# A change to a kernel

A Trainium2 kernel in raw Bass. Each change is traced through the code before it is run; then its result is given, and at the end why.

## The inputs

From the reference program:

~~~python
D_MODEL = 1024
BATCH = 1
SEQ = 512
DEPTH = 2
CHUNK = 64
ROPE_THETA = 10000.0
EPS = 1e-6
NEG = -1e30
N_BRANCH = 3
A_HEADS = 8
A_KV_HEADS = 2
A_HEAD_DIM = 64
A_WINDOW = 128
A_WIN_CHUNKS = A_WINDOW // CHUNK
A_WIDTH = A_HEADS * A_HEAD_DIM
A_KV_WIDTH = A_KV_HEADS * A_HEAD_DIM
B_HEADS = 4
B_KEY_DIM = 64
B_VAL_DIM = 128
B_GATE_RANK = 16
B_GATE_TAU = 16.0
B_KW = B_HEADS * B_KEY_DIM
B_WIDTH = B_HEADS * B_VAL_DIM
C_HEADS = 8
C_Q_RANK = 256
C_KV_RANK = 128
C_NOPE = 64
C_ROPE = 32
C_V = 64
C_WIDTH = C_HEADS * C_V
Q_BLOCK = 128
IN_SIZES = (
    A_WIDTH, A_KV_WIDTH, A_KV_WIDTH, A_WIDTH,
    B_KW, B_KW, B_WIDTH, B_GATE_RANK, B_WIDTH,
    C_Q_RANK, C_KV_RANK, C_ROPE, C_WIDTH,
    N_BRANCH * D_MODEL,
)
IN_WIDTH = sum(IN_SIZES)
kernel_name = "hybrid_swa_gla_mla_gated_merge"
_drawn_inputs = setup_inputs
def setup_inputs(seed: int = 0) -> dict:
    key = jax.random.key(seed)
    ks = jax.random.split(key, 18)
    f32 = jnp.float32
    def nrm(k, shape, scale):
        return jax.random.normal(k, shape, f32) * scale
    return {
        "x": nrm(ks[0], (BATCH, SEQ, D_MODEL), 1.0),
        "norm_g": 1.0 + nrm(ks[1], (DEPTH, D_MODEL), 0.02),
        "w_in": nrm(ks[2], (DEPTH, D_MODEL, IN_WIDTH), D_MODEL ** -0.5),
        "a_sinks": nrm(ks[3], (DEPTH, A_HEADS), 0.5),
        "w_oa": nrm(ks[4], (DEPTH, A_WIDTH, D_MODEL), A_WIDTH ** -0.5),
        "w_alpha": nrm(ks[5], (DEPTH, B_GATE_RANK, B_KW), B_GATE_RANK ** -0.5),
        "b_alpha": nrm(ks[6], (DEPTH, B_KW), 0.1),
        "b_head_g": 1.0 + nrm(ks[7], (DEPTH, B_VAL_DIM), 0.02),
        "w_ob": nrm(ks[8], (DEPTH, B_WIDTH, D_MODEL), B_WIDTH ** -0.5),
        "cq_g": 1.0 + nrm(ks[9], (DEPTH, C_Q_RANK), 0.02),
        "w_uq": nrm(ks[10], (DEPTH, C_Q_RANK, C_HEADS * (C_NOPE + C_ROPE)), C_Q_RANK ** -0.5),
        "ckv_g": 1.0 + nrm(ks[11], (DEPTH, C_KV_RANK), 0.02),
        "w_ukv": nrm(ks[12], (DEPTH, C_KV_RANK, C_HEADS * (C_NOPE + C_V)), C_KV_RANK ** -0.5),
        "w_oc": nrm(ks[13], (DEPTH, C_WIDTH, D_MODEL), C_WIDTH ** -0.5),
        "w_out": nrm(ks[14], (DEPTH, D_MODEL, D_MODEL), D_MODEL ** -0.5),
        "final_g": 1.0 + nrm(ks[15], (D_MODEL,), 0.02),
    }
def setup_inputs(seed=0):
    import zlib
    import numpy as np
    out = dict(_drawn_inputs(seed))
    spreads = {}
    factors = {'norm_g': 2.807,
     'a_sinks': 64.0,
     'b_alpha': 2.679,
     'b_head_g': 6.168,
     'cq_g': 8.0,
     'ckv_g': 8.0,
     'final_g': 8.214}
    for name, (base, spread) in spreads.items():
        noise = np.random.default_rng([zlib.crc32(name.encode()), seed]).standard_normal(out[name].shape)
        drawn = base * np.exp(spread * noise) if base else spread * noise
        out[name] = __import__('jax').numpy.asarray(drawn.astype(out[name].dtype))
    for name, factor in factors.items():
        out[name] = (out[name] * factor).astype(out[name].dtype)
    return out
~~~

## The kernel

This version passes the check below. Parts that the changes do not touch are left out, as marked.

~~~python
from contextlib import ExitStack
import numpy as np
import concourse.bass as bass
from concourse import mybir
F32 = mybir.dt.float32
F32R = mybir.dt.float32r
ALU = mybir.AluOpType
ACT = mybir.ActivationFunctionType
AX_X = mybir.AxisListType.X
DEPTH, D, S, CHUNK, P = 2, 1024, 512, 64, 128
EPS, NEG = 1e-6, -1e30
KT = D // P
TT = S // P
NC = S // CHUNK
A_HEADS, A_KV, A_DH = 8, 2, 64
GROUP = A_HEADS // A_KV
B_HEADS, B_DK, B_DV, B_RANK, B_TAU = 4, 64, 128, 16, 16.0
C_HEADS, C_QR, C_KVR, C_NOPE, C_ROPE, C_V = 8, 256, 128, 64, 32, 64
C_DH = C_NOPE + C_ROPE
A_SCALE, C_SCALE = A_DH ** -0.5, C_DH ** -0.5
BR = 512 // P
PX, PY = 0, 1
PQA = 2
PN1 = 6
PQB = 10
PCQ, PCKV = 12, 14
PN2 = 15
PG = [19, 35, 54]
PM = [23, 39, 58]
PO = [31, 50, 66]
PUKV, PUQ = 47, 48
PW = 70
PIECES = 78
RAW, HL = 3, 3
def outputs_of(p):
    if PN1 <= p < PN1 + 4 or PN2 <= p < PN2 + 4:
        return 0
    if any(o <= p < o + 4 for o in PO):
        return 2
    return {PUKV: 8, PUQ: 3, PUQ + 1: 3}.get(p, 1)
def first_output(p):
    return sum(outputs_of(q) for q in range(p))
def signals_before(p):
    return sum(max(outputs_of(q), 1) for q in range(p))
def make_schedule():
    todo = [("split_x", 0)]
    def piece(*ps):
        for p in ps:
            for q in range(4):
                todo.append(("quarter", 4 * p + q))
    def step(*names):
        for name, i in names:
            todo.append((name, i))
    piece(PX, PY)
    step(("rms", 0))
    piece(PQA)
    step(("rstd_nat", 0))
    piece(PQA + 1, PQA + 2)
    step(("gla_gate", 0))
# ... lines 60 to 87 left out
    def quarters(n):
        for _ in range(min(n, len(fill))):
            q = fill.pop(0)
            todo.append(("quarter", q))
            if q in silus:
                todo.append(("silu", silus[q]))
# ... lines 94 to 129 left out
SCHEDULE = make_schedule()
AUX = [s for s in SCHEDULE if s[0] in ("rms", "rstd_nat", "gla_gate", "gla_decay", "gla_end", "latent",
                                       "gla_norm", "turn_y")]
G_X, G_BH, G_CQ, G_CKV, SINKS = 0, 8, 9, 11, 12
PARAMS = 20
ONES, IDENT, LATER, MEMBER = 0, 128, 256, 384
CONSTS = 386
class Signal:
    def __init__(self, ctx, nc, name, per_layer, before=0):
        self.sem = ctx.enter_context(nc.semaphore(name))
        self.per_layer, self.before = per_layer, before
    def at(self, layer, n):
        assert n > 0 or self.before > 0, "a wait on a register's value needs it above zero"
        return layer * self.per_layer + (self.before + max(n, 0))
def build_hybrid_trunk(nc, x_t, pieces, params, alpha, tables, consts, final_g, out_t, k_rope_dram, q_rope_dram):
    with ExitStack() as ctx:
        def sb(name, shape, dt=F32):
            return ctx.enter_context(nc.sbuf_tensor(name, shape, dt))
        def sig(name, per_layer, before=0):
            return Signal(ctx, nc, name, per_layer, before)
        xt = sb("xt", [P, KT, S])
        act_hi = sb("act_hi", [P, KT, S], F32R)
        act_lo = sb("act_lo", [P, KT, S], F32R)
        raw = sb("raw", [P, RAW, 1024])
        w_hi = sb("w_hi", [P, HL, 1024], F32R)
        w_lo = sb("w_lo", [P, HL, 1024], F32R)
        gates = sb("gates", [P, 12, S])
# ... lines 157 to 164 left out
        rstd = sb("rstd", [P, S])
# ... lines 166 to 169 left out
        par_all = sb("par_all", [P, DEPTH, PARAMS])
        par = sb("par", [P, PARAMS])
        alpha_all = sb("alpha_all", [P, DEPTH, B_HEADS * B_DK])
        w_alpha = sb("w_alpha", [P, B_HEADS * B_DK])
        fin_g = sb("fin_g", [P, KT])
# ... lines 175 to 198 left out
        sq = [merged[:, 0, :], merged[:, 1, :]]
        sq_sum, ln_ms, ab1, second = merged[:, 2, :], merged[:, 3, :], merged[:, 4, :], merged[:, 5, :]
# ... lines 201 to 209 left out
        ring = [ctx.enter_context(nc.psum_tensor(f"ring{i}", [P, S], F32)) for i in range(3)]
        nat = [ctx.enter_context(nc.psum_tensor(f"nat{i}", [P, S], F32)) for i in range(4)]
        aux = ctx.enter_context(nc.psum_tensor("aux", [P, S], F32))
        turn_bank, o_bank = nat[2], nat[3]
        raw_loaded = [sig(f"raw_loaded{i}", 16 * PIECES // RAW) for i in range(RAW)]
        setup_loaded = sig("setup_loaded", 0)
        eps_set = sig("eps_set", 0)
        hi_split, lo_split = sig("hi_split", PIECES), sig("lo_split", PIECES)
        proj_done = sig("proj_done", signals_before(PIECES), 1)
        proj_free = sig("proj_free", first_output(PIECES), 1)
        par_set = sig("par_set", 2)
        x_hi, x_lo, x_sq, x_acc = sig("x_hi", KT), sig("x_lo", KT), sig("x_sq", KT), sig("x_acc", KT)
        aux_ready, aux_free = sig("aux_ready", len(AUX)), sig("aux_free", len(AUX), 1)
        n_norms = 3 + B_HEADS
        log_set, rough_set, newton = sig("log_set", n_norms), sig("rough_set", n_norms), sig("newton", 2 * n_norms)
        rstd_set = sig("rstd_set", 1)
# ... lines 226 to 249 left out
        sink_neg = sig("sink_neg", 1)
        merged_set = sig("merged_set", 2 * KT)
        merge_hi, merge_lo = sig("merge_hi", KT), sig("merge_lo", KT)
        out_scaled, out_sent = sig("out_scaled", 0), sig("out_sent", 0)
        def gate_index(p):
            for b in range(3):
                if PG[b] <= p < PG[b] + 4:
                    return b, p - PG[b]
                if PM[b] <= p < PM[b] + 8:
                    return b, 4 + p - PM[b]
            return None
        def attention_of(step):
            if step < TT * A_KV:
                return "a", step // A_KV, step % A_KV, step // A_KV
            c = step - TT * A_KV
            return "c", c // C_HEADS, c % C_HEADS, TT + c // C_HEADS
        block = ctx.enter_context(nc.Block())
        @block.sync
        def _(sp):
            for i in range(RAW):
                sp.dma_start(raw[:, i, :], pieces[i]).then_inc(raw_loaded[i].sem, 16)
            with sp.Fori(1, DEPTH * PIECES // RAW) as group:
                for i in range(RAW):
                    sp.wait_ge(lo_split.sem, group * RAW + (i - RAW + 1))
                    sp.dma_start(raw[:, i, :], pieces[group * RAW + i]).then_inc(raw_loaded[i].sem, 16)
            for j in range(KT):
                sp.wait_ge(out_scaled.sem, j + 1)
                sp.dma_start(out_t[:, j, :], gates[:, j, :]).then_inc(out_sent.sem, 16)
            sp.wait_ge(out_sent.sem, 16 * KT)
        @block.gpsimd
        def _(pool):
            with pool.Fori(0, DEPTH * PIECES // RAW) as group:
                for i in range(RAW):
                    pool.wait_ge(hi_split.sem, group * RAW + (i + 1))
                    nc.gpsimd.tensor_tensor(w_lo[:, i, :], raw[:, i, :], w_hi[:, i, :].bitcast(F32),
                                            ALU.subtract).then_inc(lo_split.sem, 1)
        @block.tensor
        def _(pe):
            def project(layer, quarter):
# ... lines 289 to 291 left out
                if part == 0:
                    pe.wait_ge(lo_split.sem, lo_split.at(layer, p + 1))
                natural = PN1 <= p < PN1 + 4 or PN2 <= p < PN2 + 4
                n_out = outputs_of(p)
# ... lines 296 to 307 left out
                for n in range(lo, hi):
# ... lines 309 to 347 left out
                    if p == PX:
                        pe.wait_ge(x_lo.sem, x_lo.at(layer, k + 1))
                    elif p == PW:
                        pe.wait_ge(merge_lo.sem, merge_lo.at(layer, k + 1))
# ... lines 352 to 356 left out
                        mm = pe.matmul(dst, stationary, moving, start=start and i == 0, stop=stop and i == 2)
                    if done:
                        mm.then_inc(proj_done.sem, 1)
            def aux_bank(layer, u):
                pe.wait_ge(aux_free.sem, aux_free.at(layer, u))
            pe.wait_ge(setup_loaded.sem, 16 * 7)
            pe.sem_inc(proj_done.sem, 1)
            with pe.Fori(0, DEPTH) as layer:
                u = 0
                for name, i in SCHEDULE:
                    if name == "quarter":
                        project(layer, i)
                        continue
                    if (name, i) == ("rms", 0):
                        aux_bank(layer, u)
                        pe.wait_ge(x_acc.sem, x_acc.at(layer, KT))
                        mm = pe.matmul(aux[:, :], ones, sq_sum, start=True, stop=True)
                    elif name == "rstd_nat":
                        aux_bank(layer, u)
                        pe.wait_ge(rstd_set.sem, rstd_set.at(layer, 1))
                        for t in range(TT):
                            mm = pe.transpose(aux[:, t * P:(t + 1) * P], rstd[:, t * P:(t + 1) * P], ident)
# ... lines 379 to 403 left out
                    elif name == "gla_state":
                        ready, n = (nat_free, 8) if i < 2 else (state_set, 4 * (i - 1))
                        value = pe.snap(ready.at(layer, n))
                        pe.lower_val(value)
                        pe.wait_ge(setup_loaded.sem, 16 * 7)
                        pe.wait_ge(ready.sem, value)
                        bank = nat[i % 2]
                        for c in range(2):
                            rows = slice(CHUNK * c, CHUNK * (c + 1))
                            bank = nat[2 * (i % 2) + c]
                            for h in range(B_HEADS):
                                half = slice(64 * (h % 2), 64 * (h % 2) + 64)
                                col = (h // 2) * P
                                mm = pe.matmul(bank[half, col:col + P], k_dec[rows, i, h * B_DK:(h + 1) * B_DK],
                                               v_b[rows, i, h * B_DV:(h + 1) * B_DV], start=True, stop=True)
                        mm.then_inc(state_in.sem, 1)
                    elif name == "gla_read":
                        if i == 0:
                            pe.wait_ge(state_set.sem, state_set.at(layer, 2 * NC))
                        half = slice(64 * (i % 2), 64 * (i % 2) + 64)
                        for c in range(NC):
                            cs = slice(CHUNK * c, CHUNK * (c + 1))
                            mm = pe.matmul(nat[i][:, cs], state[half, c, i // 2, :], q_b[half, i // 2, cs],
                                           start=True, stop=True)
                        mm.then_inc(read_done.sem, 1)
                    elif name == "gla_norm":
                        aux_bank(layer, u)
                        pe.wait_ge(read_sq.sem, read_sq.at(layer, i + 1))
                        mm = pe.matmul(aux[:, :], ones, o_sq[i % 2], start=True, stop=True)
                    elif name == "score_a":
                        qt, g = divmod(i, A_KV)
                        ready, n = (read_norm, B_HEADS) if i < 2 else (exp_done, i - 1)
                        value = pe.snap(ready.at(layer, n))
                        pe.lower_val(value)
                        pe.wait_ge(setup_loaded.sem, 16 * 7)
                        pe.wait_ge(ready.sem, value)
                        bank = nat[i % 2]
                        for hh in range(GROUP):
                            h = g * GROUP + hh
                            for c in range(2):
                                q0 = qt * P + c * CHUNK
                                k0, skip = (q0 - CHUNK, 0) if q0 else (0, CHUNK)
                                mm = pe.matmul(bank[c * 64:c * 64 + 64, hh * P + skip:(hh + 1) * P],
                                               q_a[:, h, q0:q0 + CHUNK],
                                               k_a[:, g, k0:q0 + CHUNK], start=True, stop=True)
                        mm.then_inc(scores_done.sem, 1)
                    elif name == "score_c":
                        qt, h = divmod(i, C_HEADS)
# ... lines 452 to 468 left out
                    elif name in ("value_a", "value_c"):
# ... lines 470 to 485 left out
                        else:
                            for b in range(qt + 1):
                                mm = pe.matmul(o_bank[:, h * C_V:(h + 1) * C_V], pt[:, b * P:(b + 1) * P],
                                               v_c[:, b, h * C_V:(h + 1) * C_V], start=b == 0, stop=b == qt)
                        mm.then_inc(value_done.sem, 1)
                    elif name == "turn_y":
                        aux_bank(layer, u)
# ... lines 493 to 495 left out
                    if (name, i) in AUX:
                        mm.then_inc(aux_ready.sem, 1)
                        u += 1
            pe.wait_ge(x_acc.sem, x_acc.at(DEPTH, KT))
            pe.wait_ge(aux_free.sem, aux_free.at(DEPTH, 0))
            pe.matmul(aux[:, :], ones, sq_sum, start=True, stop=True).then_inc(aux_ready.sem, 1)
        @block.scalar
        def _(act):
            def split_hi(layer, p):
                i = p % RAW
                act.wait_ge(raw_loaded[i].sem, raw_loaded[i].at(layer, 16 * (p // RAW + 1)))
                act.wait_ge(proj_done.sem, proj_done.at(layer, signals_before(p - HL + 1) if p >= HL else 0))
                nc.scalar.activation(w_hi[:, p % HL, :], raw[:, i, :], ACT.Copy).then_inc(hi_split.sem, 1)
            def rms_of(layer, u, place, dst, n, tmp):
                act.wait_ge(aux_ready.sem, aux_ready.at(layer, u + 1))
                nc.scalar.activation(tmp, aux[:, :], ACT.Ln, scale=1.0 / n, bias=eps[:, 0:1]).then_inc(log_set.sem, 1)
                act.wait_ge(log_set.sem, log_set.at(layer, place + 1))
                nc.scalar.activation(dst, tmp, ACT.Exp, scale=-0.5).then_inc(rough_set.sem, 1)
            def squares(layer):
                for j in range(KT):
                    if j >= 2:
                        act.wait_ge(x_acc.sem, x_acc.at(layer, j - 1))
                    nc.scalar.activation(sq[j % 2], xt[:, j, :], ACT.Square).then_inc(x_sq.sem, 1)
            act.dma_start(par_all[:, :, :], params).then_inc(setup_loaded.sem, 16)
            for j in range(2):
                half = slice(j * KT // 2, (j + 1) * KT // 2)
                act.dma_start(xt[:, half, :], x_t[:, half, :]).then_inc(setup_loaded.sem, 16)
            act.dma_start(con[:, :], consts).then_inc(setup_loaded.sem, 16)
            act.dma_start(alpha_all[96:96 + B_RANK + 1, :, :], alpha).then_inc(setup_loaded.sem, 16)
            act.dma_start(rope[:, :, :], tables).then_inc(setup_loaded.sem, 16)
            act.dma_start(fin_g[:, :], final_g).then_inc(setup_loaded.sem, 16)
            act.wait_ge(eps_set.sem, 1)
            act.wait_ge(setup_loaded.sem, 16 * 7)
            with act.Fori(0, DEPTH) as layer:
                u = 0
                for name, i in SCHEDULE:
                    if name == "split_x":
                        act.wait_ge(proj_free.sem, proj_free.at(layer, 0))
                        nc.scalar.activation(par[:, :], par_all[:, bass.ds(layer, 1), :].rearrange("p a n -> p (a n)"),
                                             ACT.Copy).then_inc(par_set.sem, 1)
                        nc.scalar.activation(w_alpha[96:96 + B_RANK + 1, :],
                                             alpha_all[96:96 + B_RANK + 1, bass.ds(layer, 1), :].rearrange(
                                                 "p a n -> p (a n)"), ACT.Copy).then_inc(par_set.sem, 1)
                        split_hi(layer, 0)
                        act.wait_ge(par_set.sem, par_set.at(layer, 1))
                        for j in range(KT):
                            nc.scalar.activation(act_hi[:, j, :], xt[:, j, :], ACT.Copy,
                                                 scale=par[:, G_X + j:G_X + j + 1]).then_inc(x_hi.sem, 1)
                            if j < HL - 1:
                                split_hi(layer, j + 1)
                        squares(layer)
                    elif name == "quarter" and i % 4 == 3:
                        p = i // 4
                        if p + HL < PIECES:
                            split_hi(layer, p + HL)
                        g = gate_index(p)
                        if g is not None:
                            b, j = g
                            act.wait_ge(proj_free.sem, proj_free.at(layer, first_output(p) + 1))
                            nc.scalar.activation(gates[:, j if j >= 4 else 8 + j, :], gates[:, j, :],
                                                 ACT.Tanh).then_inc(gate_tanh.sem, 1)
                        if p in (PCQ, PCQ + 1, PCKV):
                            n = p - PCQ
                            act.wait_ge(proj_free.sem, proj_free.at(layer, first_output(p) + 1))
                            if n == 2:
                                act.wait_ge(lat_acc.sem, lat_acc.at(layer, 1))
                            elif n == 0:
                                act.wait_ge(x_acc.sem, x_acc.at(layer, KT))
                            nc.scalar.activation(sq[n % 2], latent[:, n, :], ACT.Square).then_inc(lat_sq.sem, 1)
                        if p >= PO[2] and p < PO[2] + 4:
                            for o in range(2):
                                j = 2 * (p - PO[2]) + o
                                act.wait_ge(merged_set.sem, merged_set.at(layer, KT + j + 1))
                                nc.scalar.activation(act_hi[:, j, :], merged[:, j, :], ACT.Copy,
                                                     scale=0.5).then_inc(merge_hi.sem, 1)
                        if p == PUKV:
                            act.wait_ge(k_rope_saved.sem, k_rope_saved.at(layer, 32))
                            act.wait_ge(read_done.sem, read_done.at(layer, B_HEADS))
                            act.dma_start(k_c[C_NOPE:C_DH, :, :],
                                          k_rope_dram.unsqueeze(1).broadcast_to([C_ROPE, C_HEADS, S])
                                          ).then_inc(k_rope_placed.sem, 16)
                        if p == PUQ:
                            act.wait_ge(rope_out.sem, rope_out.at(layer, 24))
                            for half in range(2):
                                act.dma_start(q_rope_dram[half], work[:, 2 * half, :]).then_inc(q_rope_saved.sem, 16)
                            act.wait_ge(q_rope_saved.sem, q_rope_saved.at(layer, 32))
                            for half in range(2):
# ... lines 583 to 650 left out
                    elif name == "turn":
# ... lines 652 to 656 left out
                        nc.scalar.activation(prob_t[i % 2][:, 0:n], turn_bank[:, 0:n],
                                             ACT.Copy).then_inc(turn_out.sem, 1)
                    elif name == "turn_y":
                        act.wait_ge(y_pre_set.sem, y_pre_set.at(layer, BR + i + 1))
                        if i % TT == 0:
                            act.wait_ge(proj_done.sem, proj_done.at(layer, signals_before(PO[i // TT] + 4)))
                        ts = slice((i % TT) * P, (i % TT + 1) * P)
                        nc.scalar.activation(y_hi[:, :, ts], y_pre[:, :].rearrange("p (f n) -> p f n", f=BR),
                                             ACT.Copy).then_inc(y_hi_set.sem, 1)
                    if (name, i) in AUX:
                        u += 1
            act.wait_ge(proj_free.sem, proj_free.at(DEPTH, 0))
            squares(DEPTH)
            rms_of(DEPTH, 0, 0, rstd[:, :], D, ln_ms)
        @block.vector
        def _(dve):
            def add_squares(layer):
                for j in range(KT):
                    dve.wait_ge(x_sq.sem, x_sq.at(layer, j + 1))
                    if j == 0:
                        nc.vector.tensor_copy(sq_sum, sq[0]).then_inc(x_acc.sem, 1)
                    else:
                        dve.wait_ge(x_acc.sem, x_acc.at(layer, j))
                        nc.vector.tensor_tensor(sq_sum, sq_sum, sq[j % 2], ALU.add).then_inc(x_acc.sem, 1)
            def refine(layer, u, place, y, n):
                dve.wait_ge(rough_set.sem, rough_set.at(layer, place + 1))
                nc.vector.tensor_tensor(y_nat[:, :], y, y, ALU.mult).then_inc(newton.sem, 1)
                dve.wait_ge(newton.sem, newton.at(layer, 2 * place + 1))
                nc.vector.scalar_tensor_tensor(y_nat[:, :], aux[:, :], n * EPS, y_nat[:, :], ALU.add,
                                               ALU.mult).then_inc(aux_free.sem, 1)
                dve.wait_ge(aux_free.sem, aux_free.at(layer, u + 1))
                nc.vector.tensor_scalar(y_nat[:, :], y_nat[:, :], -0.5 / n, 1.5, ALU.mult,
                                        ALU.add).then_inc(newton.sem, 1)
                dve.wait_ge(newton.sem, newton.at(layer, 2 * place + 2))
                return nc.vector.tensor_tensor(y, y_nat[:, :], y, ALU.mult)
            def rotary_products(layer, before, first, second_half, cos, sin, rows, last_reader=None):
                if before:
                    dve.wait_ge(rope_out.sem, rope_out.at(layer, before))
                ops = [(0, first, cos), (1, second_half, sin), (2, second_half, cos), (3, first, sin)]
                for n, (slot, half, table) in enumerate(ops):
                    last = nc.vector.tensor_tensor(work[rows, slot, :], half, table, ALU.mult)
                    last.then_inc(rope_prod.sem, 1)
            def evacuated(layer, p, n=1):
                dve.wait_ge(proj_done.sem, proj_done.at(layer, signals_before(p) + n))
            nc.vector.memset(eps[:, :], EPS).then_inc(eps_set.sem, 1)
            dve.wait_ge(setup_loaded.sem, 16 * 7)
            for free in (proj_free, aux_free, y_nat_set):
                dve.sem_inc(free.sem, 1)
            with dve.Fori(0, DEPTH) as layer:
                u = 0
                for name, i in SCHEDULE:
                    if name == "split_x":
                        for j in range(KT):
                            dve.wait_ge(x_hi.sem, x_hi.at(layer, j + 1))
                            nc.vector.scalar_tensor_tensor(act_lo[:, j, :], xt[:, j, :], par[:, G_X + j:G_X + j + 1],
                                                           act_hi[:, j, :].bitcast(F32), ALU.mult,
                                                           ALU.subtract).then_inc(x_lo.sem, 1)
                        add_squares(layer)
                        nc.vector.tensor_scalar(neg_sink[:, :], par[:, SINKS:SINKS + A_HEADS], -1.0, None,
                                                ALU.mult).then_inc(sink_neg.sem, 1)
                        nc.vector.memset(ab1[96:128, :], 1.0).then_inc(ones_row.sem, 1)
                        nc.vector.memset(v_as[0:64, 0, :], 0.0).then_inc(v_cleared.sem, 1)
                    elif name == "rms":
                        refine(layer, u, 0, rstd[:, :], D).then_inc(rstd_set.sem, 1)
                        dve.wait_ge(rstd_set.sem, rstd_set.at(layer, 1))
                        nc.vector.tensor_tensor(cos_r, rope[:, 0, :], rstd[:, :], ALU.mult).then_inc(rope_scaled.sem, 1)
                        nc.vector.tensor_tensor(sin_r, rope[:, 1, :], rstd[:, :], ALU.mult).then_inc(rope_scaled.sem, 1)
                        dve.wait_ge(rope_scaled.sem, rope_scaled.at(layer, 2))
                        evacuated(layer, PY)
                        rx, ry = ring[first_output(PX) % 3], ring[first_output(PY) % 3]
                        rotary_products(layer, 0, rx[0:64, :], ry[0:64, :], cos_r[0:64, :], sin_r[0:64, :], slice(0, 64))
                        dve.wait_ge(ones_row.sem, ones_row.at(layer, 1))
                        nc.vector.tensor_tensor(ab1[64:112, :], rx[64:112, :], rstd[64:112, :],
                                                ALU.mult).then_inc(proj_free.sem, 1)
                        nc.vector.tensor_tensor(second[64:80, :], ry[64:80, :], rstd[64:80, :],
                                                ALU.mult).then_inc(proj_free.sem, 1)
                        dve.wait_ge(proj_free.sem, proj_free.at(layer, 2))
                        for g in range(A_KV):
                            rows = slice(32 * g, 32 * g + 32)
# ... lines 736 to 869 left out
                    elif name == "quarter" and i % 4 == 3:
# ... lines 871 to 955 left out
                        elif p in (PUQ, PUQ + 1):
# ... lines 957 to 970 left out
                            for o in ((2,) if p == PUQ else (0, 1, 2)):
# ... lines 972 to 974 left out
                                nc.vector.tensor_copy(q_c[0:64, h, :], r[0:64, :])
                                nc.vector.tensor_copy(q_c[0:64, h + 1, :], r[64:128, :]).then_inc(proj_free.sem, 1)
                        elif p >= PW:
                            evacuated(layer, p)
                            nc.vector.tensor_tensor(xt[:, p - PW, :], xt[:, p - PW, :], res,
                                                    ALU.add).then_inc(proj_free.sem, 1)
                    if (name, i) in AUX:
                        u += 1
            add_squares(DEPTH)
            refine(DEPTH, 0, 0, rstd[:, :], D).then_inc(rstd_set.sem, 1)
            dve.wait_ge(rstd_set.sem, rstd_set.at(DEPTH, 1))
            for j in range(KT):
                nc.vector.scalar_tensor_tensor(gates[:, j, :], xt[:, j, :], fin_g[:, j:j + 1], rstd[:, :], ALU.mult,
                                               ALU.mult).then_inc(out_scaled.sem, 1)
def pack_pieces(w_in, w_oa, w_ob, w_oc, w_uq, w_ukv, w_out):
    off = dict(zip(("qa", "ka", "va", "ga", "qb", "kb", "vb", "ab", "gb", "cq", "ckv", "kr", "gc", "mg"),
                   np.cumsum([0, 512, 128, 128, 512, 256, 256, 512, 16, 512, 256, 128, 32, 512])))
    out = np.zeros((DEPTH, PIECES, P, 1024), w_in.dtype)
    def put(layer, p, w, cols, tiles=None):
        w = w[:, cols].reshape(-1, P, len(cols))
        w = w if tiles is None else w[tiles]
        out[layer, p, :, :w.shape[0] * w.shape[2]] = w.transpose(1, 0, 2).reshape(P, -1)
    for l in range(DEPTH):
        w = w_in[l]
        for p, half in ((PX, 0), (PY, 1)):
            ka = [off["ka"] + 64 * g + 32 * half + r for g in range(A_KV) for r in range(32)]
            kr = [off["kr"] + 16 * half + r for r in range(16)]
            tile = out[l, p].reshape(P, KT, P)
            src = w.reshape(KT, P, -1).transpose(1, 0, 2)
            tile[:, :, 0:64] = src[:, :, ka]
            tile[:, :, 64:80] = src[:, :, kr]
            if half == 0:
                tile[:, :, 96:112] = src[:, :, off["ab"]:off["ab"] + B_RANK]
        for n in range(2):
            for half in range(2):
                put(l, PQA + 2 * n + half, w, [off["qa"] + 64 * (4 * n + h) + 32 * half + r
                                               for h in range(4) for r in range(32)])
        for n in range(4):
            put(l, PN1 + n, w, [*range(off["kb"], off["kb"] + 256), *range(off["va"], off["va"] + 128)],
                slice(2 * n, 2 * n + 2))
            put(l, PN2 + n, w, list(range(off["vb"], off["vb"] + 512)), slice(2 * n, 2 * n + 2))
        for n in range(2):
            put(l, PQB + n, w, list(range(off["qb"] + P * n, off["qb"] + P * n + P)))
            put(l, PCQ + n, w, list(range(off["cq"] + P * n, off["cq"] + P * n + P)))
        put(l, PCKV, w, list(range(off["ckv"], off["ckv"] + P)))
        for b, (gate, branch, wo) in enumerate((("gb", 1, w_ob), ("ga", 0, w_oa), ("gc", 2, w_oc))):
            for n in range(4):
                put(l, PG[b] + n, w, list(range(off[gate] + P * n, off[gate] + P * n + P)))
                put(l, PO[b] + n, wo[l], list(range(256 * n, 256 * n + 256)))
            for n in range(8):
                c = off["mg"] + D * branch + P * n
                put(l, PM[b] + n, w, list(range(c, c + P)))
        kv = C_NOPE + C_V
        put(l, PUKV, w_ukv[l], [kv * h + C_NOPE + r for h in range(C_HEADS) for r in range(C_V)]
            and [kv * h + r for h in range(C_HEADS) for r in range(C_NOPE)]
            + [kv * h + C_NOPE + r for h in range(C_HEADS) for r in range(C_V)])
        first = [C_DH * h + C_NOPE + r for h in range(C_HEADS) for r in range(16)]
        nope = [C_DH * h + r for h in range(C_HEADS) for r in range(C_NOPE)]
        put(l, PUQ, w_uq[l], first + [c + 16 for c in first] + nope[0:P])
        put(l, PUQ + 1, w_uq[l], nope[P:])
        for n in range(KT):
            put(l, PW + n, w_out[l], list(range(P * n, P * n + P)))
    return out.reshape(DEPTH * PIECES, P, 1024)
def rotary_tables():
    out = np.zeros((P, 4, S), np.float32)
    pos = np.arange(S, dtype=np.float32)
    for n, dim in enumerate((A_DH, C_ROPE)):
        inv = (10000.0 ** (-np.arange(0, dim, 2) / dim)).astype(np.float32)
        ang = (inv[:, None] * pos[None, :]).astype(np.float32)
        reps = P // len(inv)
        out[:, 2 * n] = np.tile(np.cos(ang), (reps, 1))
        out[:, 2 * n + 1] = np.tile(np.sin(ang), (reps, 1))
    return out
def constant_table():
    t = np.arange(P)
    same = t[:, None] // CHUNK == t[None, :] // CHUNK
    out = np.zeros((P, CONSTS), np.float32)
    out[:, ONES:ONES + P] = 1.0
    out[:, IDENT:IDENT + P] = np.eye(P)
    out[:, LATER:LATER + P] = (same & (t[:, None] > t[None, :])) / B_TAU
    out[:, MEMBER:MEMBER + 2] = (t[:, None] // CHUNK == np.arange(2)[None, :]) / B_TAU
    return out
def kernel(x, norm_g, w_in, a_sinks, w_oa, w_alpha, b_alpha, b_head_g, w_ob, cq_g, w_uq, ckv_g, w_ukv, w_oc, w_out,
# ... lines 1058 to 1063 left out
    params = np.zeros((P, DEPTH, PARAMS), x.dtype)
# ... lines 1065 to 1080 left out
    aps = [nc.dram_tensor(name, a.shape, mybir.dt.from_np(a.dtype), kind="ExternalInput").ap()
           for name, a in arrays.items()]
    out_t = nc.dram_tensor("out_t", (P, KT, S), F32, kind="ExternalOutput").ap()
    k_rope_dram = nc.dram_tensor("k_rope_dram", (C_ROPE, S), F32, kind="Internal").ap()
    q_rope_dram = nc.dram_tensor("q_rope_dram", (2, P, S), F32, kind="Internal").ap()
# ... lines 1086 to 1090 left out
~~~

## The check

Each version is built for the chip and then run in the instruction-level simulator with its race detector on. The run must end, and the outputs must be finite and agree with the reference within bounds. A version can fail by a data race, a semaphore race, a deadlock, NaN or inf, wrong values, a read of memory that it has not written, or a refusal by the build. The simulator fills memory that was never written with NaN and refuses most reads of bytes that still belong to an earlier tile.

## Change 1, to the kernel above

~~~diff
--- before.py
+++ after.py
@@ -51,8 +51,10 @@
     def step(*names):
         for name, i in names:
             todo.append((name, i))
-    piece(PX, PY)
+    piece(PX)
     step(("rms", 0))
+    piece(PY)
+    step(("rope_k", 0))
     piece(PQA)
     step(("rstd_nat", 0))
     piece(PQA + 1, PQA + 2)
@@ -140,7 +142,7 @@
         self.per_layer, self.before = per_layer, before
     def at(self, layer, n):
         assert n > 0 or self.before > 0, "a wait on a register's value needs it above zero"
-        return layer * self.per_layer + (self.before + max(n, 0))
+        return layer * self.per_layer + (self.before + max(n, 1 - self.before))
 def build_hybrid_trunk(nc, x_t, pieces, params, alpha, tables, consts, final_g, out_t, k_rope_dram, q_rope_dram):
     with ExitStack() as ctx:
         def sb(name, shape, dt=F32):
@@ -212,13 +214,16 @@
         aux = ctx.enter_context(nc.psum_tensor("aux", [P, S], F32))
         turn_bank, o_bank = nat[2], nat[3]
         raw_loaded = [sig(f"raw_loaded{i}", 16 * PIECES // RAW) for i in range(RAW)]
-        setup_loaded = sig("setup_loaded", 0)
+        par_loaded, setup_loaded = sig("par_loaded", 0), sig("setup_loaded", 0)
+        x_loaded = [sig(f"x_loaded{i}", 0) for i in range(KT // 2)]
         eps_set = sig("eps_set", 0)
         hi_split, lo_split = sig("hi_split", PIECES), sig("lo_split", PIECES)
-        proj_done = sig("proj_done", signals_before(PIECES), 1)
-        proj_free = sig("proj_free", first_output(PIECES), 1)
+        proj_done = sig("proj_done", signals_before(PIECES), HL + 1)
+        proj_free = sig("proj_free", first_output(PIECES), KT)
         par_set = sig("par_set", 2)
-        x_hi, x_lo, x_sq, x_acc = sig("x_hi", KT), sig("x_lo", KT), sig("x_sq", KT), sig("x_acc", KT)
+        x_hi, x_lo = sig("x_hi", KT), sig("x_lo", KT)
+        x_sq, x_acc, pool_sq = sig("x_sq", KT), sig("x_acc", KT, KT - 1), sig("pool_sq", 0)
+        act_used = sig("act_used", 3, 3)
         aux_ready, aux_free = sig("aux_ready", len(AUX)), sig("aux_free", len(AUX), 1)
         n_norms = 3 + B_HEADS
         log_set, rough_set, newton = sig("log_set", n_norms), sig("rough_set", n_norms), sig("newton", 2 * n_norms)
@@ -250,7 +255,9 @@
         sink_neg = sig("sink_neg", 1)
         merged_set = sig("merged_set", 2 * KT)
         merge_hi, merge_lo = sig("merge_hi", KT), sig("merge_lo", KT)
-        out_scaled, out_sent = sig("out_scaled", 0), sig("out_sent", 0)
+        gained, scaled_dve, scaled_pool = sig("gained", 0), sig("scaled_dve", 0), sig("scaled_pool", 0)
+        out_sent = [sig("out_sent_sp", 0), sig("out_sent_act", 0)]
+        DVE_TILES = 3
         def gate_index(p):
             for b in range(3):
                 if PG[b] <= p < PG[b] + 4:
@@ -263,6 +270,7 @@
                 return "a", step // A_KV, step % A_KV, step // A_KV
             c = step - TT * A_KV
             return "c", c // C_HEADS, c % C_HEADS, TT + c // C_HEADS
+        SETUP = 16 * 4
         block = ctx.enter_context(nc.Block())
         @block.sync
         def _(sp):
@@ -272,17 +280,36 @@
                 for i in range(RAW):
                     sp.wait_ge(lo_split.sem, group * RAW + (i - RAW + 1))
                     sp.dma_start(raw[:, i, :], pieces[group * RAW + i]).then_inc(raw_loaded[i].sem, 16)
-            for j in range(KT):
-                sp.wait_ge(out_scaled.sem, j + 1)
-                sp.dma_start(out_t[:, j, :], gates[:, j, :]).then_inc(out_sent.sem, 16)
-            sp.wait_ge(out_sent.sem, 16 * KT)
+            for j in range(DVE_TILES):
+                sp.wait_ge(scaled_dve.sem, j + 1)
+                sp.dma_start(out_t[:, j, :], gates[:, j, :]).then_inc(out_sent[0].sem, 16)
+            sp.wait_ge(out_sent[0].sem, 16 * DVE_TILES)
+            sp.wait_ge(out_sent[1].sem, 16 * (KT - DVE_TILES))
         @block.gpsimd
         def _(pool):
-            with pool.Fori(0, DEPTH * PIECES // RAW) as group:
+            def low_part(i, count):
+                pool.wait_ge(hi_split.sem, count)
+                nc.gpsimd.tensor_tensor(w_lo[:, i, :], raw[:, i, :], w_hi[:, i, :].bitcast(F32),
+                                        ALU.subtract).then_inc(lo_split.sem, 1)
+            for j in range(KT - 1):
+                pool.wait_ge(x_loaded[j // 2].sem, 16)
+                if j == 0:
+                    nc.gpsimd.tensor_tensor(sq_sum, xt[:, 0, :], xt[:, 0, :], ALU.mult).then_inc(x_acc.sem, 1)
+                else:
+                    if j > 1:
+                        pool.wait_ge(x_acc.sem, j)
+                    nc.gpsimd.tensor_tensor(ab1, xt[:, j, :], xt[:, j, :], ALU.mult).then_inc(pool_sq.sem, 1)
+                    pool.wait_ge(pool_sq.sem, j)
+                    nc.gpsimd.tensor_tensor(sq_sum, sq_sum, ab1, ALU.add).then_inc(x_acc.sem, 1)
+                if j in (0, 3, 6):
+                    low_part(j // 3, j // 3 + 1)
+            with pool.Fori(1, DEPTH * PIECES // RAW) as group:
                 for i in range(RAW):
-                    pool.wait_ge(hi_split.sem, group * RAW + (i + 1))
-                    nc.gpsimd.tensor_tensor(w_lo[:, i, :], raw[:, i, :], w_hi[:, i, :].bitcast(F32),
-                                            ALU.subtract).then_inc(lo_split.sem, 1)
+                    low_part(i, group * RAW + (i + 1))
+            pool.wait_ge(rstd_set.sem, rstd_set.at(DEPTH, 1))
+            for j in range(DVE_TILES, KT):
+                pool.wait_ge(gained.sem, j + 1)
+                nc.gpsimd.tensor_tensor(gates[:, j, :], gates[:, j, :], rstd[:, :], ALU.mult).then_inc(scaled_pool.sem, 1)
         @block.tensor
         def _(pe):
             def project(layer, quarter):
@@ -357,10 +384,12 @@
                         mm = pe.matmul(dst, stationary, moving, start=start and i == 0, stop=stop and i == 2)
                     if done:
                         mm.then_inc(proj_done.sem, 1)
+                if p == PIECES - 1 and part < 3:
+                    mm.then_inc(act_used.sem, 1)
             def aux_bank(layer, u):
                 pe.wait_ge(aux_free.sem, aux_free.at(layer, u))
-            pe.wait_ge(setup_loaded.sem, 16 * 7)
-            pe.sem_inc(proj_done.sem, 1)
+            pe.sem_inc(proj_done.sem, proj_done.before)
+            pe.sem_inc(act_used.sem, act_used.before)
             with pe.Fori(0, DEPTH) as layer:
                 u = 0
                 for name, i in SCHEDULE:
@@ -369,7 +398,8 @@
                         continue
                     if (name, i) == ("rms", 0):
                         aux_bank(layer, u)
-                        pe.wait_ge(x_acc.sem, x_acc.at(layer, KT))
+                        pe.wait_ge(setup_loaded.sem, SETUP)
+                        pe.wait_ge(x_acc.sem, x_acc.at(layer, 1))
                         mm = pe.matmul(aux[:, :], ones, sq_sum, start=True, stop=True)
                     elif name == "rstd_nat":
                         aux_bank(layer, u)
@@ -405,7 +435,7 @@
                         ready, n = (nat_free, 8) if i < 2 else (state_set, 4 * (i - 1))
                         value = pe.snap(ready.at(layer, n))
                         pe.lower_val(value)
-                        pe.wait_ge(setup_loaded.sem, 16 * 7)
+                        pe.wait_ge(setup_loaded.sem, SETUP)
                         pe.wait_ge(ready.sem, value)
                         bank = nat[i % 2]
                         for c in range(2):
@@ -435,7 +465,7 @@
                         ready, n = (read_norm, B_HEADS) if i < 2 else (exp_done, i - 1)
                         value = pe.snap(ready.at(layer, n))
                         pe.lower_val(value)
-                        pe.wait_ge(setup_loaded.sem, 16 * 7)
+                        pe.wait_ge(setup_loaded.sem, SETUP)
                         pe.wait_ge(ready.sem, value)
                         bank = nat[i % 2]
                         for hh in range(GROUP):
@@ -496,7 +526,7 @@
                     if (name, i) in AUX:
                         mm.then_inc(aux_ready.sem, 1)
                         u += 1
-            pe.wait_ge(x_acc.sem, x_acc.at(DEPTH, KT))
+            pe.wait_ge(x_acc.sem, x_acc.at(DEPTH, 1))
             pe.wait_ge(aux_free.sem, aux_free.at(DEPTH, 0))
             pe.matmul(aux[:, :], ones, sq_sum, start=True, stop=True).then_inc(aux_ready.sem, 1)
         @block.scalar
@@ -511,39 +541,40 @@
                 nc.scalar.activation(tmp, aux[:, :], ACT.Ln, scale=1.0 / n, bias=eps[:, 0:1]).then_inc(log_set.sem, 1)
                 act.wait_ge(log_set.sem, log_set.at(layer, place + 1))
                 nc.scalar.activation(dst, tmp, ACT.Exp, scale=-0.5).then_inc(rough_set.sem, 1)
-            def squares(layer):
-                for j in range(KT):
-                    if j >= 2:
-                        act.wait_ge(x_acc.sem, x_acc.at(layer, j - 1))
-                    nc.scalar.activation(sq[j % 2], xt[:, j, :], ACT.Square).then_inc(x_sq.sem, 1)
-            act.dma_start(par_all[:, :, :], params).then_inc(setup_loaded.sem, 16)
-            for j in range(2):
-                half = slice(j * KT // 2, (j + 1) * KT // 2)
-                act.dma_start(xt[:, half, :], x_t[:, half, :]).then_inc(setup_loaded.sem, 16)
+            def square(layer, n):
+                act.wait_ge(x_acc.sem, x_acc.at(layer, n - 2))
+                nc.scalar.activation(sq[n % 2], xt[:, (n - 2) % KT, :], ACT.Square).then_inc(x_sq.sem, 1)
+            act.dma_start(par_all[:, :, :], params).then_inc(par_loaded.sem, 16)
+            for j in range(KT // 2):
+                act.dma_start(xt[:, 2 * j:2 * j + 2, :], x_t[:, 2 * j:2 * j + 2, :]).then_inc(x_loaded[j].sem, 16)
             act.dma_start(con[:, :], consts).then_inc(setup_loaded.sem, 16)
             act.dma_start(alpha_all[96:96 + B_RANK + 1, :, :], alpha).then_inc(setup_loaded.sem, 16)
             act.dma_start(rope[:, :, :], tables).then_inc(setup_loaded.sem, 16)
             act.dma_start(fin_g[:, :], final_g).then_inc(setup_loaded.sem, 16)
-            act.wait_ge(eps_set.sem, 1)
-            act.wait_ge(setup_loaded.sem, 16 * 7)
+            act.wait_ge(par_loaded.sem, 16)
             with act.Fori(0, DEPTH) as layer:
                 u = 0
                 for name, i in SCHEDULE:
                     if name == "split_x":
-                        act.wait_ge(proj_free.sem, proj_free.at(layer, 0))
+                        split_hi(layer, 0)
                         nc.scalar.activation(par[:, :], par_all[:, bass.ds(layer, 1), :].rearrange("p a n -> p (a n)"),
                                              ACT.Copy).then_inc(par_set.sem, 1)
+                        act.wait_ge(par_set.sem, par_set.at(layer, 1))
+                        for j in range(KT):
+                            act.wait_ge(x_loaded[j // 2].sem, 16)
+                            act.wait_ge(proj_free.sem, proj_free.at(layer, j + 1 - KT))
+                            if j < 6:
+                                act.wait_ge(act_used.sem, act_used.at(layer, j // 2 - 2))
+                            nc.scalar.activation(act_hi[:, j, :], xt[:, j, :], ACT.Copy,
+                                                 scale=par[:, G_X + j:G_X + j + 1]).then_inc(x_hi.sem, 1)
+                            if j == 2:
+                                split_hi(layer, 1)
+                        square(layer, 1)
+                        split_hi(layer, 2)
+                        act.wait_ge(setup_loaded.sem, SETUP)
                         nc.scalar.activation(w_alpha[96:96 + B_RANK + 1, :],
                                              alpha_all[96:96 + B_RANK + 1, bass.ds(layer, 1), :].rearrange(
                                                  "p a n -> p (a n)"), ACT.Copy).then_inc(par_set.sem, 1)
-                        split_hi(layer, 0)
-                        act.wait_ge(par_set.sem, par_set.at(layer, 1))
-                        for j in range(KT):
-                            nc.scalar.activation(act_hi[:, j, :], xt[:, j, :], ACT.Copy,
-                                                 scale=par[:, G_X + j:G_X + j + 1]).then_inc(x_hi.sem, 1)
-                            if j < HL - 1:
-                                split_hi(layer, j + 1)
-                        squares(layer)
                     elif name == "quarter" and i % 4 == 3:
                         p = i // 4
                         if p + HL < PIECES:
@@ -560,7 +591,7 @@
                             if n == 2:
                                 act.wait_ge(lat_acc.sem, lat_acc.at(layer, 1))
                             elif n == 0:
-                                act.wait_ge(x_acc.sem, x_acc.at(layer, KT))
+                                act.wait_ge(x_acc.sem, x_acc.at(layer, 1))
                             nc.scalar.activation(sq[n % 2], latent[:, n, :], ACT.Square).then_inc(lat_sq.sem, 1)
                         if p >= PO[2] and p < PO[2] + 4:
                             for o in range(2):
@@ -568,6 +599,8 @@
                                 act.wait_ge(merged_set.sem, merged_set.at(layer, KT + j + 1))
                                 nc.scalar.activation(act_hi[:, j, :], merged[:, j, :], ACT.Copy,
                                                      scale=0.5).then_inc(merge_hi.sem, 1)
+                        if p > PW:
+                            square(layer, p - PW + 1)
                         if p == PUKV:
                             act.wait_ge(k_rope_saved.sem, k_rope_saved.at(layer, 32))
                             act.wait_ge(read_done.sem, read_done.at(layer, B_HEADS))
@@ -665,19 +698,25 @@
                                              ACT.Copy).then_inc(y_hi_set.sem, 1)
                     if (name, i) in AUX:
                         u += 1
-            act.wait_ge(proj_free.sem, proj_free.at(DEPTH, 0))
-            squares(DEPTH)
+            for j in range(KT):
+                act.wait_ge(proj_free.sem, proj_free.at(DEPTH, j + 1 - KT))
+                if j == KT - 1:
+                    square(DEPTH, 1)
+                nc.scalar.activation(gates[:, j, :], xt[:, j, :], ACT.Copy,
+                                     scale=fin_g[:, j:j + 1]).then_inc(gained.sem, 1)
             rms_of(DEPTH, 0, 0, rstd[:, :], D, ln_ms)
+            for j in range(DVE_TILES, KT):
+                act.wait_ge(scaled_pool.sem, j - DVE_TILES + 1)
+                act.dma_start(out_t[:, j, :], gates[:, j, :]).then_inc(out_sent[1].sem, 16)
         @block.vector
         def _(dve):
-            def add_squares(layer):
-                for j in range(KT):
-                    dve.wait_ge(x_sq.sem, x_sq.at(layer, j + 1))
-                    if j == 0:
-                        nc.vector.tensor_copy(sq_sum, sq[0]).then_inc(x_acc.sem, 1)
-                    else:
-                        dve.wait_ge(x_acc.sem, x_acc.at(layer, j))
-                        nc.vector.tensor_tensor(sq_sum, sq_sum, sq[j % 2], ALU.add).then_inc(x_acc.sem, 1)
+            def add_square(layer, n):
+                dve.wait_ge(x_sq.sem, x_sq.at(layer, n))
+                if n == 2:
+                    nc.vector.tensor_copy(sq_sum, sq[0]).then_inc(x_acc.sem, 1)
+                else:
+                    dve.wait_ge(x_acc.sem, x_acc.at(layer, n - 1))
+                    nc.vector.tensor_tensor(sq_sum, sq_sum, sq[n % 2], ALU.add).then_inc(x_acc.sem, 1)
             def refine(layer, u, place, y, n):
                 dve.wait_ge(rough_set.sem, rough_set.at(layer, place + 1))
                 nc.vector.tensor_tensor(y_nat[:, :], y, y, ALU.mult).then_inc(newton.sem, 1)
@@ -699,9 +738,8 @@
             def evacuated(layer, p, n=1):
                 dve.wait_ge(proj_done.sem, proj_done.at(layer, signals_before(p) + n))
             nc.vector.memset(eps[:, :], EPS).then_inc(eps_set.sem, 1)
-            dve.wait_ge(setup_loaded.sem, 16 * 7)
             for free in (proj_free, aux_free, y_nat_set):
-                dve.sem_inc(free.sem, 1)
+                dve.sem_inc(free.sem, free.before)
             with dve.Fori(0, DEPTH) as layer:
                 u = 0
                 for name, i in SCHEDULE:
@@ -711,7 +749,7 @@
                             nc.vector.scalar_tensor_tensor(act_lo[:, j, :], xt[:, j, :], par[:, G_X + j:G_X + j + 1],
                                                            act_hi[:, j, :].bitcast(F32), ALU.mult,
                                                            ALU.subtract).then_inc(x_lo.sem, 1)
-                        add_squares(layer)
+                        add_square(layer, 1)
                         nc.vector.tensor_scalar(neg_sink[:, :], par[:, SINKS:SINKS + A_HEADS], -1.0, None,
                                                 ALU.mult).then_inc(sink_neg.sem, 1)
                         nc.vector.memset(ab1[96:128, :], 1.0).then_inc(ones_row.sem, 1)
@@ -719,8 +757,10 @@
                     elif name == "rms":
                         refine(layer, u, 0, rstd[:, :], D).then_inc(rstd_set.sem, 1)
                         dve.wait_ge(rstd_set.sem, rstd_set.at(layer, 1))
+                        dve.wait_ge(setup_loaded.sem, SETUP)
                         nc.vector.tensor_tensor(cos_r, rope[:, 0, :], rstd[:, :], ALU.mult).then_inc(rope_scaled.sem, 1)
                         nc.vector.tensor_tensor(sin_r, rope[:, 1, :], rstd[:, :], ALU.mult).then_inc(rope_scaled.sem, 1)
+                    elif name == "rope_k":
                         dve.wait_ge(rope_scaled.sem, rope_scaled.at(layer, 2))
                         evacuated(layer, PY)
                         rx, ry = ring[first_output(PX) % 3], ring[first_output(PY) % 3]
@@ -978,14 +1018,16 @@
                             evacuated(layer, p)
                             nc.vector.tensor_tensor(xt[:, p - PW, :], xt[:, p - PW, :], res,
                                                     ALU.add).then_inc(proj_free.sem, 1)
+                            if p > PW:
+                                add_square(layer, p - PW + 1)
                     if (name, i) in AUX:
                         u += 1
-            add_squares(DEPTH)
+            add_square(DEPTH, 1)
             refine(DEPTH, 0, 0, rstd[:, :], D).then_inc(rstd_set.sem, 1)
             dve.wait_ge(rstd_set.sem, rstd_set.at(DEPTH, 1))
-            for j in range(KT):
-                nc.vector.scalar_tensor_tensor(gates[:, j, :], xt[:, j, :], fin_g[:, j:j + 1], rstd[:, :], ALU.mult,
-                                               ALU.mult).then_inc(out_scaled.sem, 1)
+            for j in range(DVE_TILES):
+                dve.wait_ge(gained.sem, j + 1)
+                nc.vector.tensor_tensor(gates[:, j, :], gates[:, j, :], rstd[:, :], ALU.mult).then_inc(scaled_dve.sem, 1)
 def pack_pieces(w_in, w_oa, w_ob, w_oc, w_uq, w_ukv, w_out):
     off = dict(zip(("qa", "ka", "va", "ga", "qb", "kb", "vb", "ab", "gb", "cq", "ckv", "kr", "gc", "mg"),
                    np.cumsum([0, 512, 128, 128, 512, 256, 256, 512, 16, 512, 256, 128, 32, 512])))
~~~

### Trace

1. The diff, in order.
   - `make_schedule`: PX, rms, PY, a new step `rope_k`, then PQA.
   - `Signal.at`: clamp becomes `max(n, 1 - self.before)`.
   - Signals: `par_loaded`, `x_loaded[4]`, `pool_sq`, `act_used` (3, before 3), `gained`, `scaled_dve`, `scaled_pool`, two `out_sent`; `proj_done` before 4, `proj_free` before 8, `x_acc` before 7.
   - SP: sends output tiles 0 to 2 only and waits for both output signals.
   - Pool: first sum of squares into `sq_sum` through `ab1`, the first three low parts, and the final scaling of tiles 3 to 7.
   - PE: `act_used` increments, initial `sem_inc`s, rms waits on `x_acc.at(layer, 1)`, setup wait 64.
   - ACT: `square(layer, n)` one tile at a time; split DMAs; reordered `split_x`; squares inside the PW pieces; final gain and output DMAs. The `eps_set` wait goes.
   - DVE: `add_square`, one per PW piece; `rope_k`; final scaling of three tiles.

2. `at` and the initial counts. For `proj_done`, n = 0 gives layer*per + 4, and PE adds 4 at the start. For `proj_free`, `dve.sem_inc(free.sem, free.before)` adds 8. Negative n now reaches into the previous layer, so ring banks must continue across layers: the outputs are 55 single, 24 from PO, 8 and 6, total 93, and 93 % 3 = 0. The bank sequence continues. Closed as far as printed; the ring waits inside `project` are left out.

3. Does the missing `eps_set` wait expose `eps`? `rms_of` waits on `aux_ready`, from a PE matmul that waited for `x_acc` 8. That eighth increment is DVE's `add_square(0, 1)`, later on the DVE queue than the memset; the Trainium skill gives VectorE as strict FIFO, with a held-off start behind each earlier op's drain. The memset is behind several instructions. Closed.

4. Pool's opening sum. j = 0 writes `sq_sum` and sets `x_acc` 1. j = 1 writes `ab1`, waits `pool_sq` 1, adds, `x_acc` 2. j = 2 waits `x_acc` 2 before reusing `ab1`. j = 6 ends at 7. At j = 1 the add reads `sq_sum` written at j = 0 with no `x_acc` wait. The `pool_sq` wait for the second instruction lies between. DVE's first increment waits for `x_acc.at(0, 0)` = 7, so the two sources of `x_acc` are ordered. `ab1` is then reset by DVE only after that wait. No fault followed from this step.

5. `low_part(j // 3, ...)` at j = 0, 3, 6 waits for `hi_split` 1, 2, 3. ACT gives these after raw loads, `x_loaded` and initial counts; `split_hi(layer, 2)` follows `square(layer, 1)`, which waits `x_acc.at(0, -1)` = 6. Pool reaches 6 at j = 5, before its `low_part(2, 3)`. No cycle.

6. `act_hi` overwritten in layer 1: `split_hi(1, 0)` comes first and waits `proj_done.at(1, 0)`, every projection signal of layer 0. That covers all PE reads of `act_hi`, and `par` and `w_alpha` rewrites too. The `act_used` waits 4, 5, 6 are met by the three increments of piece 77. The read of `xt[:, j, :]` there waits `proj_free.at(1, j - 7)`, exactly the residual add of tile j. Closed.

7. Setup data. ACT reads `xt` behind `x_loaded[j // 2]`; Pool waits on the same; DVE reads `xt` behind `x_hi`. `par_all` has its own signal, and `con`, `alpha_all`, `rope`, `fin_g` sit behind 64. The `rope_k` name has no matmul on PE and is not in AUX, so u stays aligned. Closed.

8. Squares inside the PW pieces. ACT runs `if p > PW: square(layer, p - PW + 1)`, which does
   `act.wait_ge(x_acc.sem, x_acc.at(layer, n - 2))` and then reads `xt[:, (n - 2) % KT, :]`. The tile is written by DVE in `nc.vector.tensor_tensor(xt[:, p - PW, :], xt[:, p - PW, :], res, ALU.add).then_inc(proj_free.sem, 1)`. Which wait puts ACT's read after that write?
   - First trip, layer 0, p = 71, n = 2: the wait is `x_acc` >= 7, long met. It reads `xt[0]`, which DVE rewrites after `evacuated(layer, 70)`.
   - Middle trip, p = 74, n = 5: the wait is 7 + 3 = 10, given by `add_square(0, 3)`, which DVE issues in piece 72 after writing `xt[2]`. The read is `xt[3]`, written in piece 73.
   - Last trip, p = 77, n = 8: the wait is 13, from `add_square(0, 6)` in piece 75 after `xt[5]`. The read is `xt[6]`, written in piece 76.
   The `x_acc` wait frees the `sq` slot and proves tile n - 3 only; the tile read is n - 2.

9. Could another wait close the gap? Earlier in the same quarter, `split_hi(layer, p + HL)` waits for `proj_done` of piece p, for p up to 74. That is PE's progress and says piece p - 1 is in PSUM, not that DVE has added it. Does PE's ring wait, in left-out lines, imply it? If PE needed every earlier output freed before a piece, PY would need PX freed, but PX is freed in `rope_k` only after `evacuated(layer, PY)`; that would hang the passing code as well. So piece p can require at most outputs before p - 1, and `xt[p - 1 - PW]` stays uncovered. For p = 75 to 77, `p + HL < PIECES` is false and not even that wait remains. No `proj_free` wait stands before `square` here, unlike step 6 and the final loop, and the printed gate, latent and PO branches do not apply at p > 70.

10. Consequence on the clock. After `add_square(0, 5)` in DVE's piece 74, ACT's `square(0, 7)` at p = 76 is released with 12 and reads `xt[5]`, whose residual waits for PE to finish piece 75. ACT may thus square the old tile, so the norm would be wrong too. The read and DVE's write have no order in either direction, since DVE's add waits only for `proj_done`.

11. Remaining places. The `sq` and `sq_sum` overwrites of `merged` tiles 0 to 2 follow PE's waits on all `merge_lo` in piece 70. `square(1, 1)` waits 14, after `add_square(0, 7)`, the previous reader of `sq[1]`. The final loop waits `proj_free` before each tile; `gained` guards both scalers, Pool also waits `rstd_set` 3, and every output DMA follows its scaled signal. All operands are SBUF for Pool.

12. Weighing: the fault of steps 8 to 10 is present in both layers and on every schedule as an unordered pair on `xt`, ACT's square against DVE's residual add. Stale squares would also give wrong values, but the race detector meets the pair during layer 0, before outputs are compared. The forecast is a data race.

Verdict before the run: it fails with a data race (chance of passing: 5 in 100).

### Result

The version failed with a data race.

~~~text
RaceCondition: Single-core race (core 0)
READ(xt) without proper synchronization with prior op WRITE(xt) which is DVE instruction #428, but this READ is only synchronized with DVE instructions through #427.
Prior Instruction I-6460 : DVE TensorTensor wait:S[proj_done]>=R[DVE_tmp_6457] out=[dt.float32@xt_set:[[4096, 128], [1, 512]]] in=[dt.float32@xt_set:[[4096, 128], [1, 512]], dt.float32@ring1_set:[[512, 128], [1, 512]]] op=AluOpType.add  update:S[proj_free]++1
Current Instruction I-4750 : ACT Activation wait:S[x_acc]>=R[Activation_tmp_4747] out=[dt.float32@merged_set:[[4096, 128], [1, 512]]] in=[dt.float32@xt_set:[[4096, 128], [1, 512]], 0, 1, 0] func=ActivationFunctionType.Square  update:S[x_sq]++1
~~~

## Trying a fix

Steps 8 and 9 found this fault. I-4750 is ACT's square, released by x_acc; I-6460 is DVE's residual add into xt, DVE #428, one past the covered #427. Its ring1 fits pieces 70, 73 and 76. ACT needs proj_free for piece p - 1.

~~~diff
--- before.py
+++ after.py
@@ -601,4 +601,5 @@
                                                      scale=0.5).then_inc(merge_hi.sem, 1)
                         if p > PW:
+                            act.wait_ge(proj_free.sem, proj_free.at(layer, first_output(p)))
                             square(layer, p - PW + 1)
                         if p == PUKV:
~~~

PW pieces have one output each, so first_output(p) counts the residual add of piece p - 1, which wrote the tile read. That add needs only proj_done and earlier squares, so no cycle arises. The two squares outside the pieces already follow proj_free. The remaining risk is a fault hidden in layer 1, in the final output, or in left-out lines whose waits use the changed starting counts; none shows in the printed code. Chance of passing: 80 in 100.

The patched version passed the check.

The run confirms that the added `proj_free` wait closes the reported pair and that no second fault appears under the simulator; the patched version was not run on a chip. The patch cures the fault. It gives up only the freedom of ACT to start a square before DVE has added that tile, which the data never allowed. The squares stay inside the PW pieces, and no other printed place needs mending.

## Why change 1 failed

The rule that decides the case comes from the message and the code: a read on another engine must be ordered after the write, for example by a wait on the write's own increment or by a chain of waits that follows from it; here nothing gives that order. Before the change, `squares(layer)` ran after `proj_free.at(layer, 0)`, which covers every residual add of the layer before. At p = 71 in layer 0 the added wait has the value 94 (8 + 86), which includes the increment of piece 70. A chip could be harmed too (not run): the Trainium skill's architecture overview calls the engines independent processors, so ACT could square a stale tile.

The trace in hindsight. Step 8 decided it: the read is tile n - 2, and the wait proves at most tile n - 3. Its "proves tile n - 3 only" holds from n = 4 on; at n = 3 the wait of 8 is met by `add_square(0, 1)` in `split_x`, so at n = 2 and n = 3 it proves no residual add of that layer. Its counts recount correctly (7, 10, 13), as do 93 outputs in step 2 and 12 in step 10.

Step 3 is false where it says "a held-off start behind each earlier op's drain": the Trainium skill's VectorE page says that an op that is not held starts earlier. The conclusion stands, since the eighth `x_acc` increment is made by a DVE compute instruction later on the queue than the memset, and it covers the earlier ones. Step 9 argued from ring waits in left-out lines of `project`; the message confirms that no such wait covers the write. Of the three ring1 pieces, the message's DVE #428 is the residual add of piece 70.

The patched version's pass settles, for the simulator only, the doubts closed in steps 2, 4, 5 and 6. Step 1's "one per PW piece" is inexact: `if p > PW` leaves piece 70 without an `add_square`, and the first one is in `split_x`. The trace named no second fault, and the run showed none.

To carry over. When a batch of reads is spread into the pieces that produce the data, check that each read is ordered after the producer's write of that tile, by a wait on its increment or through other waits. A wait that only frees the destination slot need not give that order.
